# A change to a kernel

A Trainium2 kernel in raw Bass. Each change is traced through the code before it is run; then its result is given, and at the end why.

## The inputs

From the reference program:

~~~python
D_MODEL = 2048
BATCH = 1
SEQ = 256
DEPTH = 1
GRID_W = 64
CTX_LEN = 256
EPS = 1e-6
RWKV_HEADS = 16
RWKV_HEAD = 64
RWKV_DIM = RWKV_HEADS * RWKV_HEAD
DECAY_LORA = 96
AAA_LORA = 96
GATE_LORA = 256
N_DIR = 2
DECAY_SCALE = math.exp(-0.5)
LNX_EPS = 64e-5
MLA_HEADS = 16
Q_LORA = 512
KV_LORA = 512
QK_NOPE = 128
QK_ROPE = 64
V_HEAD = 128
ROPE_THETA = 10000.0
ATTN_SCALE = (QK_NOPE + QK_ROPE) ** -0.5
Q_BLOCK = 128
D_FF = 5632
CONV_W = 3
N_BRANCH = 2
RWKV_IN = 3 * RWKV_DIM + N_DIR * DECAY_LORA + N_DIR * AAA_LORA + GATE_LORA
MLA_IN = Q_LORA + KV_LORA + QK_ROPE
GATE_IN = N_BRANCH * D_MODEL
D_IN = RWKV_IN + MLA_IN + GATE_IN
RWKV_SPLITS = [RWKV_DIM, 2 * RWKV_DIM, 3 * RWKV_DIM,
               3 * RWKV_DIM + N_DIR * DECAY_LORA,
               3 * RWKV_DIM + N_DIR * (DECAY_LORA + AAA_LORA)]
DEPTH_2 = 2
D_POOL = D_MODEL // 2
D_ATTN = D_MODEL // 2
D_MIX = D_POOL + D_ATTN
POOL_WINDOWS = (2, 4, 8, 16)
N_POOL_GROUPS = len(POOL_WINDOWS)
O_POOL_V = 0
def setup_inputs(seed=0):
    out = dict(first_inputs(seed))
    for name, value in second_inputs(seed + 1).items():
        if name != "x":
            out[name + "_2"] = value
    return out
def setup_inputs(seed=0):
    import zlib
    import numpy as np
    out = dict(_drawn_inputs(seed))
    spreads = {}
    factors = {'norm_mix_pre': 4.66,
     'norm_mix_post': 8.0,
     'norm_ffn_pre': 6.715,
     'norm_ffn_post': 8.0,
     'rwkv_k_k': 46.211,
     'rwkv_k_a': 6.018,
     'rwkv_lnx_w': 38.494,
     'rwkv_lnx_b': 37.079,
     'mla_q_norm': 8.0,
     'mla_kv_norm': 8.0,
     'gate_b': 8.0,
     'ffn_conv_b': 8.0,
     'norm_w_2': 4.159,
     'pool_scale_2': 6.495,
     'q_norm_w_2': 8.0,
     'k_norm_w_2': 8.0,
     'lambda_q1_2': 3.711,
     'lambda_k1_2': 23.709,
     'lambda_k2_2': 7.969,
     'subln_w_2': 42.324}
    for name, (base, spread) in spreads.items():
        noise = np.random.default_rng([zlib.crc32(name.encode()), seed]).standard_normal(out[name].shape)
        drawn = base * np.exp(spread * noise) if base else spread * noise
        out[name] = __import__('jax').numpy.asarray(drawn.astype(out[name].dtype))
    for name, factor in factors.items():
        out[name] = (out[name] * factor).astype(out[name].dtype)
    return out
~~~

## The kernel

This version passes the check below. Parts that the changes do not touch are left out, as marked.

~~~python
from contextlib import ExitStack
import numpy as np
import concourse.bass as bass
from concourse import mybir
F32 = mybir.dt.float32
F32R = mybir.dt.float32r
ACT = mybir.ActivationFunctionType
ALU = mybir.AluOpType
AX = mybir.AxisListType
P = 128
D = 2048
DC = D // P
TOK = 256
T2 = 2 * TOK
N = 512
EPS = 1e-6
RW = 1024
LORA = 96
MLA0 = 3 * RW + 4 * LORA + 256
# ... lines 20 to 29 left out
HL = 4
LA = 3
# ... lines 32 to 38 stand in the diff
for _l in range(2):
    PHASES += [(f"poolv{_l}", 2, 16, 4, 3), (f"qkv{_l}", 2, 48, 12, 9), (f"poolg{_l}", 2, 16, 4, 3),
# ... lines 41 to 50 left out
C0, B0, D1 = _bases()
# ... lines 52 to 54 left out
RED_MID = RED_EARLY + 8 * RED_GATE + 4 * RED_WOUT
RED_ALL = RED_MID + 10 * RED_FFN
# ... lines 57 to 64 left out
VCOLS = _o
# ... lines 66 to 68 left out
COFF, _o = {}, 0
for _n, _w in CONST:
# ... lines 71 to 76 stand in the diff
    HOFF[_n] = _o
    _o += _w
# ... lines 79 to 81 left out
def constants():
# ... lines 83 to 98 left out
    put("eps", np.tile(np.array([[EPS, LNX_EPS]], np.float32), (P, 1)))
# ... lines 100 to 102 left out
    rot = np.zeros((P, P), np.float32)
# ... lines 104 to 118 left out
    first = [masks[0], masks[0].T]
# ... lines 120 to 129 left out
def head_constants():
    c = np.zeros((P, HCOLS), np.float32)
    half, row = np.arange(P) // 64, np.arange(P) % 32
    for i, n in enumerate("qk"):
        c[np.arange(P), HOFF["sum_" + n] + 2 * i + half] = 1
        c[:, HOFF["spread_" + n]:HOFF["spread_" + n] + P] = row[:, None] == 2 * i + half[None, :]
    c[:, HOFF["sum_o"]] = 1
    c[:, HOFF["spread_o"]:HOFF["spread_o"] + P] = (row == 0)[:, None]
    return c
def at(labels, label, it=0, base=0):
# ... lines 140 to 142 left out
        self.eng, self.sem, self.n, self.it, self.per, self.n0 = eng, sem, 0, 0, 0, 0
    def then(self, ins):
        ins.then_inc(self.sem, 1)
        self.n += 1
        self.eng.wait_ge(self.sem, self.it * self.per + self.n)
    def loop(self, it, per):
        self.it, self.per, self.n0 = it, per, self.n
# ... lines 150 to 152 left out
        self.it, self.per = 0, 0
def build(nc, A, out):
    ctx = ExitStack()
    with ctx:
        def sem(name):
            return ctx.enter_context(nc.semaphore(name))
        SBUF0 = 16512
        def sb(name, shape, kb, dt=F32):
            return nc.alloc_sbuf_tensor_at(name, shape, dt, offset=SBUF0 + int(kb * 1024))
        psum = ctx.enter_context(nc.psum_tensor("psum", [P, 8, 512], F32))
        PS = [psum[:, i, :] for i in range(8)]
        raw = sb("raw", [P, RAW, 2, N], 0)
        whi = sb("whi", [P, HL, N], 16, F32R)
        wlo = sb("wlo", [P, HL, N], 24, F32R)
# ... lines 167 to 173 stand in the diff
        vec = sb("vec", [P, VCOLS], 64.75)
        mod1 = sb("mod1", [P, 96, 2], 67)
        mod2 = sb("mod2", [P, 96, 2], 67.75)
        gain = sb("gain", [P, DC, 2], 68.5)
        cT = sb("cT", [P, 2, DC, 2], 68.75)
# ... lines 179 to 181 left out
        smx = sb("smx", [P, 16], 69.375)
# ... lines 183 to 193 stand in the diff
        cqlo = sb("cqlo", [P, 4, TOK], D0 + 84, F32R)
        kpe = sb("kpe", [P, T2], D0 + 88)
        oT = sb("oT", [P, 16, TOK], D0 + 90)
        ckv = sb("ckv", [P, 4, T2], D0 + 106)
        cq = sb("cq", [P, 4, TOK], D0 + 114)
        nsq1 = sb("nsq1", [P, 2, T2], D0 + 118)
        nrs1 = sb("nrs1", [P, T2], D0 + 122)
        nap1 = sb("nap1", [P, 3, T2], D0 + 124)
        ropet = sb("ropet", [P, 2, TOK], D0 + 135)
# ... lines 203 to 207 left out
        qpad = sb("qpad", [P, 2, TOK], D0 + 117)
# ... lines 209 to 277 left out
        x1 = sb("x1", [P, DC, TOK], D0 + 88)
# ... lines 279 to 281 left out
        ge = sb("ge", [P, 4, TOK], D0 + 4.25)
# ... lines 283 to 289 stand in the diff
        nrs6 = sb("nrs6", [P, T2], D0 + 74)
# ... lines 291 to 305 left out
        stmp = sb("stmp", [P, 2, T2], D0 + 96)
# ... lines 307 to 313 stand in the diff
        def H(name, rows=slice(0, P)):
            return hcon[rows, HOFF[name]:HOFF[name] + dict(HEAD_CONST)[name]]
        def V(name, i=0, n=1):
            return vec[:, VOFF[name] + i:VOFF[name] + i + n]
        def Vd(name, i, n=1):
            return vec[:, bass.ds(VOFF[name] + i, n)]
# ... lines 320 to 326 stand in the diff
        w_used = sem("w_used")
# ... lines 328 to 334 stand in the diff
        mod_ready = sem("mod_ready")
        sc_zero = sem("sc_zero")
        red_in = [sem(f"red_in{i}") for i in range(2)]
        red_done = sem("red_done")
        cond_in = sem("cond_in")
        cond_ready = sem("cond_ready")
# ... lines 341 to 348 stand in the diff
        n_f32 = sem("n_f32")
        n_hi = sem("n_hi")
        n_lo = sem("n_lo")
        dve_own = sem("dve_own")
        act_own = sem("act_own")
        mla_pe = sem("mla_pe")
# ... lines 355 to 361 stand in the diff
        MLA_ACT = ["exp0", "exp1", "exp2", "pT0", "exp3", "pT1", "pT2", "pT3"]
# ... lines 363 to 398 left out
        x1_in = sem("x1_in")
# ... lines 400 to 406 left out
        crow_in = sem("crow_in")
# ... lines 408 to 417 left out
        sg_done = sem("sg_done")
# ... lines 419 to 425 stand in the diff
        QK_HEADS = [0, 4, 1, 5, 2, 6, 3, 7]
# ... lines 427 to 447 left out
        nsq_of = [nsq0, nsq1, nsq1, nsq3, nsq3, nsq3, nsq6, nsq6]
        nrs_of = [nrs0, nrs1, nrs2, nrs3, nrs3, nrs3, nrs6, nrs6]
# ... lines 450 to 456 stand in the diff
        x2_keep = nc.dram_tensor("x2_keep", (P, DC, T2), F32, kind="Internal").ap()
        block = ctx.enter_context(nc.Block())
        @block.sync
        def _(sp):
            def seg(view, c0, lc0, nch):
                for r in range(nch // 2):
                    lc = lc0 + 2 * r
                    src = view(r)
                    c = c0 + lc
                    if not isinstance(c, int) or c >= 2 * RAW:
# ... lines 467 to 494 stand in the diff
                seg(cols(A["w_uq"], cq_, 384), C0["mla"] + it * 8, 4, 4)
            with sp.Fori(0, 4) as it:
                col = sp.snap(it * N + RW)
                seg(cols(w_in, col), C0["kv"] + it * 16, 0, 16)
            with sp.Fori(0, 2) as it:
                col = sp.snap(it * N)
# ... lines 501 to 503 left out
            with sp.Fori(0, 8) as it:
                col = sp.snap(it * N + GATE0)
                seg(cols(w_in, col), C0["gate"] + it * 16, 0, 16)
            for name, w in (("rproj", "w_rwkv_proj"), ("mproj", "w_mla_proj"), ("wout", "w_out")):
                n = 8 if name == "rproj" else 16
                with sp.Fori(0, 4) as it:
                    col = sp.snap(it * N)
# ... lines 511 to 517 left out
            with sp.Fori(0, 10) as it:
                c = C0["ffn"] + it * 48
                col, r0, r1 = sp.snap(it * N + N), sp.snap(it * N), sp.snap(it * N + 256)
# ... lines 521 to 524 left out
            for l in range(2):
                w = A["w_in_2"][l]
                def pairs(name, col0):
                    with sp.Fori(0, 2) as it:
                        col = sp.snap(it * N + col0)
                        seg(cols(w, col), C0[f"{name}{l}"] + it * 16, 0, 16)
                pairs("poolv", 0)
                with sp.Fori(0, 2) as it:
                    c = C0[f"qkv{l}"] + it * 48
                    cq_, ck, cv = sp.snap(it * N + 2048), sp.snap(it * N + 3072), sp.snap(it * N + 4096)
                    for i, col in enumerate((cq_, ck, cv)):
                        seg(cols(w, col), c, 16 * i, 16)
                pairs("poolg", 1024)
                pairs("attng", 5120)
# ... lines 539 to 553 stand in the diff
                        pool.wait_ge(red_done, 2 * m - 2)
                    pool.dma_start(red_raw[m % 2][:, :], A["w_adaT"][m // 2 * P:m // 2 * P + P, m % 2 * HALF:m % 2 * HALF + HALF]).then_inc(red_in[m % 2], 16)
            def ada_half(w, col, it, j, kh):
                c = 8 * j + kh
                if not isinstance(it, int) or it > 0 or c >= ADA_RAW:
                    pool.wait_ge(ada_used, 24 * it + c - ADA_RAW + 1 + 8 * ADA_HEAD)
# ... lines 560 to 566 stand in the diff
            pool.sem_inc(sh_free, 1)
# ... lines 568 to 650 left out
            pool.wait_ge(ada_used, 8 * (ADA_HEAD + 24))
# ... lines 652 to 654 left out
            pool.wait_ge(o_in, 16)
# ... lines 656 to 673 stand in the diff
                pool.dma_start(x2_keep, xall[:, :, :]).then_inc(x2_saved, 16)
                pool.wait_ge(x2_saved, 16 * l + 16)
                pool.wait_ge(n_lo, (3 + l) * DC + 8)
                pool.dma_start(pw[:, :, :, :], A["pool_w"][l].rearrange("g (k p) n -> p g k n", p=P)).then_inc(pw_in, 16)
                pool.wait_ge(pw_in, 16 * l + 16)
                pool.wait_ge(at_dve[l], 2 * len(AT_DVE[l]))
                pool.dma_start(xall[:, :, :], x2_keep).then_inc(x2_in, 16)
                pool.wait_ge(x2_in, 16 * l + 16)
        @block.tensor
        def _(pe):
            def ada_mm(kh, src):
                for kk in range(2):
                    for nh in range(2):
                        t = 32 * (2 * kk + nh)
                        mm = pe.matmul(PS[4][t:t + 32, 0:256], sc[:, 2 * kh + kk, :], src[:, kk, nh * 256:nh * 256 + 256],
                                       start=(kh == 0), stop=(kh == 7), tile_position=(0, t))
                mm.then_inc(ada_used, 1)
# ... lines 691 to 696 left out
            def ada_final(g, cond):
                pe.wait_ge(ada_out, g + 1)
                for m in range(4):
                    mm = pe.matmul(PS[4][:, 256 + 2 * m:258 + 2 * m], ada_sb[:, (m % 2) * P:(m % 2) * P + P],
                                   C("sel", 4 * cond + 2 * (m // 2), 4 * cond + 2 * (m // 2) + 2), start=True, stop=True)
                mm.then_inc(ada_fin, 1)
            def seg(c0, lc0, nch, b0, nblk, product, each=True, ready=None, between=None, parts=None):
                for k in range(nch):
                    slot = (lc0 + k) % HL
                    pe.wait_ge(w_lo, c0 + lc0 + k + 1)
                    if ready is not None:
                        pe.wait_ge(n_lo, ready + k + 1)
                    if parts and k % parts[1] == 0:
                        pe.wait_ge(s_lo, parts[0] + k // parts[1] + 1)
                    for m in range(nblk):
                        if k == 0 and callable(each):
                            each(m)
                        elif k == 0 and each:
                            pe.wait_ge(blk_free, b0 + m - 3)
                        pairs, dst, first = product(m, k, slot)
                        for i, (l, r) in enumerate(pairs):
                            mm = pe.matmul(dst, l, r, start=(k == 0 and i == 0 and first), stop=(k == nch - 1 and i == 2),
                                           skip_group_check=True)
                        if k == nch - 1 and m < nblk - 1:
                            mm.then_inc(blk_done, 1)
                    mm.then_inc(w_used, 1)
                    if between:
                        between(k)
            def rows(xhi, xlo, T, bank=0):
                def product(m, k, slot):
                    wh, wl = whi[:, slot, m * P:m * P + P], wlo[:, slot, m * P:m * P + P]
                    return [(wh, xhi(k)), (wh, xlo(k)), (wl, xhi(k))], PS[bank + m][:, 0:T], True
                return product
            h2 = rows(lambda k: hhi[:, :, k, :], lambda k: hlo[:, :, k, :], T2)
# ... lines 731 to 775 stand in the diff
                    return [(wh, ckvhi[:, k, :]), (wh, ckvlo[:, k, :]), (wl, ckvhi[:, k, :])], PS[m][:, :], True
                t = m - 2
                wh, wl = whi[:, slot, 256:512], wlo[:, slot, 256:512]
# ... lines 779 to 787 stand in the diff
                pe.matmul(PS[3][:, 0:TOK], rot, qraw[:, :], start=True, stop=True).then_inc(mla_pe, 1)
                def scores(u):
# ... lines 790 to 795 left out
                    pe.matmul(PS[u % 2][:, :], qpad[:, h, q0:q0 + P], kpe[:, :], start=False, stop=True).then_inc(mla_pe, 1)
                def turn(u):
# ... lines 798 to 800 left out
                    for kt in range(4):
                        tr = pe.transpose(PS[6][:, kt * P:kt * P + P], prob[:, u, kt * P:kt * P + P], ident)
# ... lines 803 to 1110 left out
            with pe.Fori(0, 10) as it:
                c, b = C0["ffn"] + it * 48, B0["ffn"] + it * 8
                seg(c, 0, 16, b, 4, f1, False, between=lambda k: k == 3 and pe.wait_ge(blk_free, b))
                down(c, 16, it, b)
                seg(c, 32, 16, b + 4, 4, f1_up, lambda m: pe.wait_ge(dn_free, it * 16 + 8 + m + 1),
# ... lines 1116 to 1128 stand in the diff
            for l in range(2):
                norm(DC, T2)
                hl = h2 if l == 0 else h1
                T = T2 if l == 0 else TOK
# ... lines 1133 to 1225 left out
                        seg(C0[f"{name}{l}"] + it * 16, 0, 16, B0[f"{name}{l}"] + it * 4, 4, hl)
# ... lines 1227 to 1239 stand in the diff
            def hi(c0, lcs, width=N):
                for lc in lcs:
                    c = c0 + lc
                    if lc % 2 == 0:
                        act.wait_ge(raw_in[(lc // 2) % RAW], 2 * c0 + 16 * (lc // 8 + 1))
                    if not isinstance(c, int) or c >= HL:
                        act.wait_ge(w_used, c - HL + 1)
                    act.activation(whi[:, lc % HL, 0:width], raw[:, (lc // 2) % RAW, lc % 2, 0:width], ACT.Copy).then_inc(w_hi, 1)
            def ada_take(g):
                act.wait_ge(ada_used, g * 8 + 8)
                act.activation(ada_sb[:, :], PS[4][:, 0:256], ACT.Copy).then_inc(ada_out, 1)
            def block_done(c_end, d0, m, nblk):
                if m < nblk - 1:
                    act.wait_ge(blk_done, d0 + m + 1)
# ... lines 1254 to 1310 stand in the diff
                d0 = D1["mla"] + it * 7
                hi(c, range(LA, 4))
                hi(c, range(4, 4 + LA), 384)
                act.wait_ge(n_lo, DC + 8)
                for m, dst in enumerate((k_sb[:, 0, :], k_sb[:, 1, :], v_sb[:, 0:2, :], v_sb[:, 2:4, :])):
                    if m == 3:
                        act.wait_ge(w_used, c + 4)
                    else:
                        act.wait_ge(blk_done, d0 + (1, 2, 4)[m])
                    act.activation(dst, PS[m][:, :], ACT.Copy).then_inc(blk_free, 1)
# ... lines 1321 to 1553 left out
            with act.Fori(0, 10) as it:
# ... lines 1555 to 1557 left out
                gelu(it + 1, c)
# ... lines 1559 to 1571 stand in the diff
                else:
                    norm(lambda k: xall[:, k, :], DC, T2, D, lambda k: act.wait_ge(blk_free, B0["out0"] + k + 1))
                split(DC, T2, nap6, lambda k: hhi[:, :, k, :], C0[f"poolv{l}"])
                T = T2 if l == 0 else TOK
# ... lines 1576 to 1660 left out
                act.wait_ge(w_used, C0[f"out{l}"])
                split_hi(mix[:, :, t0:T2], mixhi[:, :, t0:T2], lambda g: act.wait_ge(sg_done, 16 * l + 16), 2)
# ... lines 1663 to 1672 stand in the diff
            def lo(c0, lcs, width=N):
                for lc in lcs:
                    dve.wait_ge(w_hi, c0 + lc + 1)
                    dve.tensor_tensor(wlo[:, lc % HL, 0:width], raw[:, (lc // 2) % RAW, lc % 2, 0:width],
                                      whi[:, lc % HL, 0:width].bitcast(F32), ALU.subtract).then_inc(w_lo, 1)
            def reduced(n, cond, junk, acc=None):
                m, j = n // 2, n % 2
                dve.wait_ge(red_in[m % 2], 16 * (m // 2) + 16)
                if n >= 2:
                    dve.wait_ge(red_done, n - 1)
# ... lines 1683 to 1686 left out
            def ada_bias(g, mod, bias, n):
                dve.wait_ge(ada_fin, g + 1)
                dve.tensor_tensor(mod[:, bass.ds(n, 4), :], PS[4][:, 256:264].rearrange("p (m j) -> p m j", j=2),
                                  Vd(bias, n, 4).unsqueeze(2).to_broadcast([P, 4, 2]), ALU.add).then_inc(mod_ready, 1)
            nn, na = [0], [0]
            def norm_scale():
                rs = nrs_of[nn[0]]
                dve.wait_ge(n_std, nn[0] + 1)
                own.then(dve.reciprocal(rs[:, 0:nt_of[nn[0]]], rs[:, 0:nt_of[nn[0]]]))
                nn[0] += 1
                return rs
            def rest(T, buf, dst, upto_):
                while rest.n < upto_:
                    k = rest.n
                    dve.wait_ge(n_hi, k + 1)
                    d = rest.dst[k]
# ... lines 1703 to 1713 stand in the diff
                        dve.wait_ge(n_f32, i)
                    own.then(dve.tensor_tensor(buf[:, 0, 0:T], src(k), rs[:, 0:T], ALU.mult))
                    if T == T2:
                        own.then(dve.tensor_scalar(buf[:, 1 + i % 2, 0:TOK], buf[:, 0, 0:TOK], gain[:, k, 1:2], shift(k, 1), ALU.mult, ALU.add))
                        dve.tensor_scalar(buf[:, 1 + i % 2, TOK:T2], buf[:, 0, TOK:T2], gain[:, k, 0:1], shift(k, 0), ALU.mult, ALU.add).then_inc(n_f32, 1)
                    else:
                        dve.tensor_scalar(buf[:, 1 + i % 2, 0:T], buf[:, 0, 0:T], gain[:, k, 0:1], shift(k, 0), ALU.mult, ALU.add).then_inc(n_f32, 1)
                    rest.dst[i] = (lo_of(k), hi_of(k))
                    na[0] += 1
                    if after is not None and k >= 3:
# ... lines 1724 to 1730 stand in the diff
                    if i - rest.n >= 2:
                        rest(T, buf, None, i - 1)
                    if i >= 2:
                        dve.wait_ge(n_lo, i - 1)
                    dve.scalar_tensor_tensor(buf[:, 1 + i % 2, 0:T], src(k), g(k), rs[:, 0:T], ALU.mult, ALU.mult).then_inc(n_f32, 1)
# ... lines 1736 to 1739 left out
            dve.wait_ge(const_in, 48)
# ... lines 1741 to 1770 stand in the diff
                c = C0["mla"] + it * 8
                lo(c, range(LA, 4))
                lo(c, range(4, 4 + LA), 384)
                lo(c, range(4 + LA, 8), 384)
                lo(c, range(8, 8 + LA))
                dve.wait_ge(mla_pe, at(MLA_PE, "rot", it))
# ... lines 1777 to 1779 left out
                dve.tensor_tensor(qpad[64:P, 1, :], ropet[64:P, 0, :], ropet[64:P, 1, :], ALU.add).then_inc(mla_dve, 1)
# ... lines 1781 to 2168 left out
            for l in range(2):
# ... lines 2170 to 2173 left out
                T = T2 if l == 0 else TOK
# ... lines 2175 to 2296 left out
def layout(x):
# ... lines 2298 to 2302 left out
    vec = [fm(x["b_ada"][0]), fm(x["norm_mix_pre"][0]), fm(x["norm_mix_post"][0]), fm(x["norm_ffn_pre"][0]),
# ... lines 2304 to 2309 left out
    vec = np.ascontiguousarray(np.concatenate(vec, 1))
# ... lines 2311 to 2313 left out
    pvec = np.stack([fm(v).T for v in pair], 2)
    pvec = np.concatenate([pvec, np.zeros_like(pvec[:1])], 0)
    pvec2 = np.stack([fm(v).T for v in (x["rwkv_lnx_w"][0], x["rwkv_lnx_b"][0])], 2)
# ... lines 2317 to 2322 stand in the diff
    uq = x["mla_w_uq"][0].reshape(512, 8, 2, 192)
    uq = np.concatenate([uq[..., :128].reshape(512, 8, 256), uq[..., 128:].reshape(512, 8, 128)], 2).reshape(512, 8 * 384)
    ukv = x["mla_w_ukv"][0].reshape(512, 8, 2, 2, 128).transpose(0, 1, 3, 2, 4).reshape(512, 8 * 512)
# ... lines 2326 to 2332 stand in the diff
            "w_gate": x["ffn_w_gate"][0], "w_val": x["ffn_w_val"][0], "w_down": x["ffn_w_down"][0],
            "w_ada_2": np.ascontiguousarray(w_ada_2[:, :8 * N]), "w_adaT": np.ascontiguousarray(w_ada_2[:, 8 * N:].T), "cond": cond, "w_in_2": x["w_in_2"], "pool_w": x["pool_w_2"], "w_out_2": x["w_out_2"]}
def kernel(**inputs):
    import concourse.bacc as bacc
    from concourse.bass_utils import run_bass_kernel_spmd
# ... lines 2338 to 2344 stand in the diff
~~~

## The check

Each version is built for the chip and then run in the instruction-level simulator with its race detector on. The run must end, and the outputs must be finite and agree with the reference within bounds. A version can fail by a data race, a semaphore race, a deadlock, NaN or inf, wrong values, a read of memory that it has not written, or a refusal by the build. The simulator fills memory that was never written with NaN and refuses most reads of bytes that still belong to an earlier tile.

## Change 1, to the kernel above

~~~diff
--- before.py
+++ after.py
@@ -32,7 +32,7 @@
 ADA_RAW = 3
 ADA_HEAD = 8
 HALF = D // 2
-PHASES = [("ckv", 1, 16, 4, 3), ("cq", 1, 16, 4, 3), ("kpe", 1, 16, 1, 0), ("mla", 8, 8, 7, 7),
+PHASES = [("ckv", 1, 16, 4, 3), ("kpe", 1, 16, 1, 0), ("cq", 1, 16, 4, 3), ("mla", 8, 8, 7, 7),
           ("kv", 4, 16, 4, 3), ("r", 2, 16, 4, 3), ("lora", 1, 16, 4, 3), ("gl", 1, 16, 2, 1),
           ("rwkv", 8, 0, 0, 0), ("gate", 8, 16, 4, 3), ("rproj", 4, 8, 4, 3), ("mproj", 4, 16, 4, 3),
           ("wout", 4, 16, 4, 3), ("ffn0", 1, 32, 8, 6), ("ffn", 10, 48, 8, 18), ("ffn1", 1, 16, 0, 12)]
@@ -71,6 +71,7 @@
     COFF[_n] = _o
     _o += _w
 CCOLS = _o
+CFIRST = COFF["rot"]
 HEAD_CONST = [("sum_q", 32), ("sum_k", 32), ("sum_o", 32), ("spread_q", 128), ("spread_k", 128), ("spread_o", 128)]
 HOFF, _o = {}, 0
 for _n, _w in HEAD_CONST:
@@ -167,7 +168,7 @@
         ada_raw = [sb(f"ada_raw{i}", [P, 2, N], kb) for i, kb in enumerate((32, 36, 60.5))]
         red_raw = [sb(f"red_raw{i}", [P, HALF], 32 + 4 * i) for i in range(2)]
         red_sum = sb("red_sum", [P, 2, 2], 64.5)
-        ada_head = sb("ada_head", [P, 2, 8, 2, N], 70)
+        ada_head = sb("ada_head", [P, 8, 2, N], 70 + 64)
         ada_sb = sb("ada_sb", [P, 256], 40)
         sc = sb("sc", [P, DC, 32], 43)
         con = sb("con", [P, CCOLS], 45)
@@ -183,11 +184,10 @@
         D0 = 70
         hhi = sb("hhi", [P, 2, DC, TOK], D0 + 0, F32R)
         hlo = sb("hlo", [P, 2, DC, TOK], D0 + 32, F32R)
-        xrow = sb("xrow", [P, 4, D], D0 + 64)
         xT = sb("xT", [P, DC, T2], D0 + 96)
         nsq0 = sb("nsq0", [P, 2, T2], D0 + 128)
         nrs0 = sb("nrs0", [P, T2], D0 + 132)
-        nap0 = sb("nap0", [P, 3, T2], D0 + 64)
+        nap0 = sb("nap0", [P, 3, T2], 32)
         ckvhi = sb("ckvhi", [P, 4, T2], D0 + 64, F32R)
         ckvlo = sb("ckvlo", [P, 4, T2], D0 + 72, F32R)
         cqhi = sb("cqhi", [P, 4, TOK], D0 + 80, F32R)
@@ -283,7 +283,6 @@
         uhi = sb("uhi", [P, 4, TOK], D0 + 32, F32R)
         ulo = sb("ulo", [P, 4, TOK], D0 + 36, F32R)
         yffn = sb("yffn", [P, DC, TOK], D0 + 64)
-        crow = sb("crow", [P, 2, D], D0 + 0)
         xall = sb("xall", [P, DC, T2], D0 + 104)
         nap6 = sb("nap6", [P, 3, T2], D0 + 64)
         nsq6 = sb("nsq6", [P, 2, T2], D0 + 84)
@@ -307,7 +306,6 @@
         pw = sb("pw", [P, 4, 2, 256], D0 + 120)
         xp = sb("xp", [P, 2, 2, TOK + 32], D0 + 128)
         sw = sb("sw", [P, 2, 2, TOK + 32], D0 + 132.5)
-        orow = sb("orow", [P, 2, D], D0 + 0)
         def C(name, a=0, b=None):
             w = dict(CONST)[name]
             return con[:, COFF[name] + a:COFF[name] + (w if b is None else b)]
@@ -320,7 +318,7 @@
         ident, ones, bones, bmean, rot = C("ident"), C("ones"), C("bones"), C("bmean"), C("rot")
         cos, sin = C("cos"), C("sin")
         const_in = sem("const_in")
-        rows_in = sem("rows_in")
+        xT_in = [sem(f"xT_in{i}") for i in range(4)]
         raw_in = [sem(f"raw_in{i}") for i in range(RAW)]
         w_hi = sem("w_hi")
         w_lo = sem("w_lo")
@@ -328,7 +326,7 @@
         blk_done = sem("blk_done")
         blk_free = sem("blk_free")
         ada_in = [sem(f"ada_in{i}") for i in range(ADA_RAW)]
-        ada_hin = [sem(f"ada_hin{i}") for i in range(2)]
+        ada_hin = [sem(f"ada_hin{i}") for i in range(8)]
         ada_used = sem("ada_used")
         ada_out = sem("ada_out")
         ada_fin = sem("ada_fin")
@@ -341,8 +339,6 @@
         cond_st = sem("cond_st")
         cond_in2 = sem("cond_in2")
         sc_ready = sem("sc_ready")
-        tr_done = sem("tr_done")
-        tr_out = sem("tr_out")
         n_sq = sem("n_sq")
         n_mm = sem("n_mm")
         n_std = sem("n_std")
@@ -355,7 +351,6 @@
         mla_act = sem("mla_act")
         mla_dve = sem("mla_dve")
         rope_mm = sem("rope_mm")
-        x_saved = sem("x_saved")
         w_in = A["w_in"]
         MLA_PE = ["rot", "S0", "S1", "S2", "S3", "T0", "T1", "PV0", "T2", "T3", "PV1"]
         MLA_DVE = ["q", "nmx0", "nmx1", "pn0", "nmx2", "pn1", "nmx3", "pn2", "pn3", "o0", "o1"]
@@ -419,7 +414,7 @@
         at_pe = [sem(f"at_pe{l}") for l in range(2)]
         at_act = [sem(f"at_act{l}") for l in range(2)]
         at_dve = [sem(f"at_dve{l}") for l in range(2)]
-        fin_tr, fin_cp, out_st = sem("fin_tr"), sem("fin_cp"), sem("out_st")
+        out_st = sem("out_st")
         TILES = [[0, 1, 2, 3], [2, 3]]
         UNITS = [[(h, t) for h in range(4) for t in TILES[l]] for l in range(2)]
         last_of = lambda l, u: UNITS[l][u][1] == 3
@@ -450,7 +445,6 @@
         nt_of = [T2, T2, TOK, TOK, TOK, TOK, T2, T2]
         def like(buf, dst):
             return buf.rearrange("p (s t) -> p s t", t=TOK) if len(dst.shape) == 3 else buf
-        x_keep = nc.dram_tensor("x_keep", (P, DC, TOK), F32, kind="Internal").ap()
         rkv = nc.dram_tensor("rkv", (24, P, T2), F32, kind="Internal").ap()
         o_keep = nc.dram_tensor("o_keep", (P, 16, TOK), F32, kind="Internal").ap()
         cond_keep = nc.dram_tensor("cond_keep", (P, 2, D), F32, kind="Internal").ap()
@@ -467,28 +461,26 @@
                         sp.wait_ge(w_lo, c - 2 * RAW + 2)
                     slot = (lc // 2) % RAW
                     sp.dma_start(raw[:, slot, :, 0:src.shape[2]], src).then_inc(raw_in[slot], 16)
-            def cols(w, col, n=N):
-                return lambda r: w[256 * r:256 * r + 256, bass.ds(col, n)].rearrange("(a p) n -> p a n", p=P)
-            sp.dma_start(con[:, :], A["consts"]).then_inc(const_in, 16)
+            def cols(w, col, n=N, r0=0):
+                return lambda r: w[256 * (r + r0):256 * (r + r0) + 256, bass.ds(col, n)].rearrange("(a p) n -> p a n", p=P)
+            sp.dma_start(cT[:, :, :, :], A["cT"]).then_inc(const_in, 16)
             sp.dma_start(vec[:, :], A["vec"]).then_inc(const_in, 16)
-            sp.dma_start(cT[:, :, :, :], A["cT"]).then_inc(const_in, 16)
-            for t in range(2):
-                sp.dma_start(xrow[:, t, :], A["ctx"][P * t:P * t + P, :]).then_inc(rows_in, 16)
-                sp.dma_start(xrow[:, 2 + t, :], A["x"][P * t:P * t + P, :]).then_inc(rows_in, 16)
-            def ada_group(p, col, it=None):
+            sp.dma_start(con[:, 0:CFIRST], A["consts"][:, 0:CFIRST]).then_inc(const_in, 16)
+            def ada_group(g):
+                col = (g + 4) % ADA_HEAD * N
                 for kh in range(8):
-                    if it is not None:
-                        sp.wait_ge(ada_used, it * 16 + 8 * p - 15 + kh)
-                    sp.dma_start(ada_head[:, p, kh, :, :], A["w_ada"][256 * kh:256 * kh + 256, bass.ds(col, N)].rearrange("(a p) n -> p a n", p=P)).then_inc(ada_hin[p], 16)
-            for p in range(2):
-                ada_group(p, p * N)
-            with sp.Fori(1, ADA_HEAD // 2) as it:
-                c0, c1 = sp.snap(it * 2 * N), sp.snap(it * 2 * N + N)
-                ada_group(0, c0, it)
-                ada_group(1, c1, it)
-            seg(cols(w_in, MLA0 + 512), C0["ckv"], 0, 16)
+                    n = 8 * g + kh
+                    if n >= 8:
+                        sp.wait_ge(ada_used, n - 7)
+                    sp.dma_start(ada_head[:, kh, :, :], A["w_ada"][256 * kh:256 * kh + 256, col:col + N].rearrange("(a p) n -> p a n", p=P)).then_inc(ada_hin[kh], 16)
+            for g in range(5):
+                ada_group(g)
+            for r0, r1, g in ((0, 4, 5), (4, 6, 6), (6, 8, 7)):
+                seg(cols(w_in, MLA0 + 512, N, r0), C0["ckv"], 2 * r0, 2 * (r1 - r0))
+                ada_group(g)
+            sp.dma_start(con[:, CFIRST:CCOLS], A["consts"][:, CFIRST:CCOLS]).then_inc(const_in, 16)
+            seg(cols(A["w_kpe"], 0, P), C0["kpe"], 0, 16)
             seg(cols(w_in, MLA0), C0["cq"], 0, 16)
-            seg(cols(A["w_kpe"], 0, P), C0["kpe"], 0, 16)
             with sp.Fori(0, 8) as it:
                 cu, cq_ = sp.snap(it * N), sp.snap(it * 384)
                 seg(cols(A["w_ukv"], cu), C0["mla"] + it * 8, 0, 4)
@@ -539,15 +531,14 @@
                 with sp.Fori(0, 4) as it:
                     col = sp.snap(it * N)
                     seg(cols(A["w_out_2"][l], col), C0[f"out{l}"] + it * 16, 0, 16)
-            for t in range(2):
-                sp.wait_ge(fin_cp, 32)
-                sp.dma_start(out[P * t:P * t + P, :], orow[:, t, :]).then_inc(out_st, 16)
-            sp.wait_ge(out_st, 32)
+            for k0, k1 in ((0, 4), (4, 8), (8, 12), (12, 13), (13, 14), (14, 15), (15, 16)):
+                sp.wait_ge(blk_free, B0["out1"] + k1)
+                sp.dma_start(out[:, k0:k1, :], xall[:, k0:k1, TOK:T2]).then_inc(out_st, 16)
+            sp.wait_ge(out_st, 7 * 16)
         @block.gpsimd
         def _(pool):
-            pool.wait_ge(tr_out, DC)
-            pool.dma_start(x_keep, xT[:, :, TOK:T2]).then_inc(x_saved, 16)
-            pool.wait_ge(x_saved, 16)
+            for i in range(4):
+                pool.dma_start(xT[:, 4 * i:4 * i + 4, :], A["xT"][:, 4 * i:4 * i + 4, :]).then_inc(xT_in[i], 16)
             def reduce_in(n0, n1):
                 for m in range(n0 // 2, n1 // 2):
                     if m >= 2:
@@ -560,7 +551,6 @@
                 if not isinstance(it, int):
                     pool.sem_inc(pool_gate, 1)
                 pool.dma_start(ada_raw[c % ADA_RAW][:, :, :], A[w][256 * kh:256 * kh + 256, bass.ds(col, N)].rearrange("(a p) n -> p a n", p=P)).then_inc(ada_in[c % ADA_RAW], 16)
-            pool.wait_ge(ada_fin, ADA_HEAD)
             pool.wait_ge(mla_dve, 8 * len(MLA_DVE))
             pool.dma_start(o_keep, oT[:, :, :]).then_inc(o_saved, 16)
             pool.dma_start(cond_e[:, :, :], A["cond"]).then_inc(cond_in, 16)
@@ -656,18 +646,17 @@
             reduce_in(RED_EARLY + 4, RED_EARLY + 8 * RED_GATE + 4)
             pool.wait_ge(cond_in2, 16)
             pool.wait_ge(s_lo, 2 + 4)
-            pool.dma_start(x1[:, :, :], x_keep).then_inc(x1_in, 16)
+            pool.dma_start(x1[:, :, :], A["xT"][:, :, TOK:T2]).then_inc(x1_in, 16)
             pool.wait_ge(x1_in, 16)
             reduce_in(RED_EARLY + 8 * RED_GATE + 4, RED_ALL)
             pool.wait_ge(u_lo, 44)
-            for t in range(2):
-                pool.dma_start(crow[:, t, :], A["ctx_2"][P * t:P * t + P, :]).then_inc(crow_in, 16)
+            pool.wait_ge(red_done, RED_ALL)
+            pool.dma_start(xall[:, :, 0:TOK], A["ctx_2T"]).then_inc(crow_in, 16)
             pool.dma_start(hcon[:, :], A["hconsts"]).then_inc(hcon_in, 16)
             pool.wait_ge(hcon_in, 16)
-            pool.wait_ge(crow_in, 32)
+            pool.wait_ge(crow_in, 16)
             for l in range(2):
                 if l == 0:
-                    pool.wait_ge(tr_out, 2 * DC)
                     pool.wait_ge(x1_done, 2 * DC)
                 else:
                     pool.wait_ge(blk_free, B0["poolv1"])
@@ -731,45 +720,51 @@
             h1 = rows(lambda k: hhi[:, 1, k, :], lambda k: hlo[:, 1, k, :], TOK)
             nq = [0]
             nn = [0]
+            def norm_step(k, n, T):
+                pe.wait_ge(n_sq, nq[0] + 1)
+                if k == 0 and nn[0] > 0:
+                    pe.wait_ge(n_std, nn[0])
+                pe.matmul(PS[5][:, 0:T], ones, nsq_of[nn[0]][:, nq[0] % 2, 0:T], start=(k == 0),
+                          stop=(k == n - 1)).then_inc(n_mm, 1)
+                nq[0] += 1
+                nn[0] += k == n - 1
             def norm(n, T):
                 for k in range(n):
-                    pe.wait_ge(n_sq, nq[0] + 1)
-                    if k == 0 and nn[0] > 0:
-                        pe.wait_ge(n_std, nn[0])
-                    pe.matmul(PS[5][:, 0:T], ones, nsq_of[nn[0]][:, nq[0] % 2, 0:T], start=(k == 0),
-                              stop=(k == n - 1)).then_inc(n_mm, 1)
-                    nq[0] += 1
-                nn[0] += 1
+                    norm_step(k, n, T)
+            def head_group(g):
+                if g:
+                    pe.wait_ge(mod_ready, g)
+                for kh in range(8):
+                    pe.wait_ge(ada_hin[kh], 16 * g + 16)
+                    ada_mm(kh, ada_head[:, kh, :, :])
+            def head_final(g):
+                ada_final(g, 0)
             pe.wait_ge(const_in, 48)
-            pe.wait_ge(rows_in, 64)
-            for d in range(DC):
-                if d >= 2:
-                    pe.wait_ge(tr_out, d - 1)
-                for t in range(4):
-                    tr = pe.transpose(PS[6 + d % 2][:, t * P:t * P + P], xrow[:, t, d * P:d * P + P], ident)
-                tr.then_inc(tr_done, 1)
+            pe.wait_ge(sc_ready, 2)
+            head_group(0)
             norm(DC, T2)
-            pe.wait_ge(sc_ready, 2)
-            with pe.Fori(0, ADA_HEAD // 2) as it:
-                for p in range(2):
-                    g = it * 2 + p
-                    pe.wait_ge(ada_hin[p], it * 128 + 128)
-                    if p == 1:
-                        pe.wait_ge(mod_ready, g)
-                    for kh in range(8):
-                        ada_mm(kh, ada_head[:, p, kh, :, :])
-                    ada_final(g, 0)
-                pe.wait_ge(mod_ready, it * 2 + 2)
-            seg(C0["ckv"], 0, 16, 0, 4, h2, each=False, ready=0)
-            pe.wait_ge(blk_free, B0["cq"])
-            seg(C0["cq"], 0, 16, 0, 4, h1, each=False)
+            head_final(0)
+            for g in range(1, 5):
+                head_group(g)
+                head_final(g)
+            def shifts(k):
+                if k % 4 == 0 and k < 12:
+                    head_group(5 + k // 4)
+                if k % 4 == 1 and k < 12:
+                    head_final(5 + k // 4)
+            def key_steps(k):
+                if k == 2:
+                    pe.wait_ge(const_in, 64)
+                    pe.wait_ge(blk_free, B0["kpe"] + 1)
+                    pe.matmul(PS[6][:, 0:TOK], rot, kpe[:, TOK:T2], start=True, stop=True).then_inc(rope_mm, 1)
+                if 3 <= k < 7:
+                    norm_step(k - 3, 4, T2)
+            seg(C0["ckv"], 0, 16, 0, 4, h2, each=False, ready=0, between=shifts)
+            pe.wait_ge(mod_ready, ADA_HEAD)
+            seg(C0["kpe"], 0, 16, 0, 1, rows(lambda k: hhi[:, :, k, :], lambda k: hlo[:, :, k, :], T2, 4), each=False)
             pe.wait_ge(blk_free, B0["kpe"])
-            seg(C0["kpe"], 0, 16, 0, 1, h2, each=False)
-            norm(4, T2)
-            norm(4, TOK)
-            pe.wait_ge(blk_free, B0["mla"])
-            pe.matmul(PS[6][:, 0:TOK], rot, kpe[:, TOK:T2], start=True, stop=True).then_inc(rope_mm, 1)
-            pe.wait_ge(n_lo, DC + 8)
+            seg(C0["cq"], 0, 16, 0, 4, h1, each=False, between=key_steps)
+            pe.wait_ge(n_lo, DC + 4)
             def ukv(m, k, slot):
                 if m < 2:
                     wh, wl = whi[:, slot, m * P:m * P + P], wlo[:, slot, m * P:m * P + P]
@@ -779,9 +774,11 @@
                 xh, xl = ckvhi[:, k, t * P:t * P + P], ckvlo[:, k, t * P:t * P + P]
                 return [(xh, wh), (xh, wl), (xl, wh)], PS[2 + t // 2][:, (t % 2) * 256:(t % 2) * 256 + 256], t % 2 == 0
             uq = rows(lambda k: cqhi[:, k, :], lambda k: cqlo[:, k, :], TOK)
-            with pe.Fori(0, 8) as it:
+            for it in range(8):
                 pe.wait_ge(blk_free, B0["mla"] + it * 7)
-                seg(C0["mla"] + it * 8, 0, 4, 0, 6, ukv, each=False)
+                seg(C0["mla"] + it * 8, 0, 4, 0, 6, ukv, each=False, between=lambda k: it == 0 and k == 0 and norm(4, TOK))
+                if it == 0:
+                    pe.wait_ge(n_lo, DC + 8)
                 pe.wait_ge(blk_free, B0["mla"] + it * 7 + 4)
                 seg(C0["mla"] + it * 8, 4, 4, 0, 3, uq, each=False)
                 pe.wait_ge(blk_free, B0["mla"] + it * 7 + 7)
@@ -1116,13 +1113,6 @@
                     between=lambda k: k == 3 and pe.wait_ge(dn_free, it * 16 + 16))
             down(C0["ffn1"], 0, 10)
             pe.wait_ge(dn_free, 160 + 12)
-            pe.wait_ge(crow_in, 32)
-            for d in range(DC):
-                if d >= 2:
-                    pe.wait_ge(tr_out, DC + d - 1)
-                for t in range(2):
-                    tr = pe.transpose(PS[6 + d % 2][:, t * P:t * P + P], crow[:, t, d * P:d * P + P], ident)
-                tr.then_inc(tr_done, 1)
             norm(DC, TOK)
             pe.wait_ge(lam_pr, 1)
             pe.matmul(PS[7][:, 256:260], ones, lam[:, 0:4], start=True, stop=True).then_inc(lam_mm, 1)
@@ -1227,13 +1217,6 @@
                 xm = rows(lambda k: mixhi[:, k, t0:T2], lambda k: mixlo[:, k, t0:T2], T)
                 with pe.Fori(0, 4) as it:
                     seg(C0[f"out{l}"] + it * 16, 0, 16, B0[f"out{l}"] + it * 4, 4, xm, parts=(10 + 8 * l, 2))
-            pe.wait_ge(blk_free, B0["out1"] + 16)
-            for d in range(DC):
-                for t in range(2):
-                    i = 2 * d + t
-                    if i >= 2:
-                        pe.wait_ge(fin_cp, i - 1)
-                    pe.transpose(PS[6 + t][:, 0:P], xall[:, d, TOK + t * P:TOK + t * P + P], ident).then_inc(fin_tr, 1)
         @block.scalar
         def _(act):
             own = Own(act, act_own)
@@ -1254,57 +1237,62 @@
                 else:
                     act.wait_ge(w_used, c_end)
             nq, nn, na = [0], [0], [0]
+            def square(src, T, ready=None):
+                if ready:
+                    ready()
+                if nq[0] >= 2:
+                    act.wait_ge(n_mm, nq[0] - 1)
+                act.activation(nsq_of[nn[0]][:, nq[0] % 2, 0:T], src, ACT.Square).then_inc(n_sq, 1)
+                nq[0] += 1
+            def root(T, width):
+                act.wait_ge(n_mm, nq[0])
+                act.activation(nrs_of[nn[0]][:, 0:T], PS[5][:, 0:T], ACT.Sqrt, bias=C("eps", 0, 1), scale=1.0 / width).then_inc(n_std, 1)
+                nn[0] += 1
             def norm(src, n, T, width, ready=None):
-                sq, rs = nsq_of[nn[0]], nrs_of[nn[0]]
                 for k in range(n):
-                    if ready:
-                        ready(k)
-                    if nq[0] >= 2:
-                        act.wait_ge(n_mm, nq[0] - 1)
-                    act.activation(sq[:, nq[0] % 2, 0:T], src(k), ACT.Square).then_inc(n_sq, 1)
-                    nq[0] += 1
-                act.wait_ge(n_mm, nq[0])
-                act.activation(rs[:, 0:T], PS[5][:, 0:T], ACT.Sqrt, bias=C("eps", 0, 1), scale=1.0 / width).then_inc(n_std, 1)
-                nn[0] += 1
-            def split(n, T, buf, dst, after=None):
+                    square(src(k), T, ready and (lambda: ready(k)))
+                root(T, width)
+            def split(n, T, buf, dst, after=None, width=N, then=None):
                 for k in range(n):
                     act.wait_ge(n_f32, na[0] + 1)
                     act.activation(dst(k), like(buf[:, 1 + na[0] % 2, 0:T], dst(k)), ACT.Copy).then_inc(n_hi, 1)
                     na[0] += 1
                     if after is not None and k >= 2:
-                        hi(after, [LA + k - 2])
+                        hi(after, [LA + k - 2], width if LA + k - 2 >= 16 else N)
+                    if then:
+                        then(k)
             act.wait_ge(const_in, 48)
             act.wait_ge(sc_zero, 1)
             for j in range(2):
                 act.activation(sc[:, :, 2 * j:2 * j + 2], cT[:, j, :, :], ACT.Silu).then_inc(sc_ready, 1)
-            for d in range(DC):
-                act.wait_ge(tr_done, d + 1)
-                act.activation(xT[:, d, :], PS[6 + d % 2][:, :], ACT.Copy).then_inc(tr_out, 1)
-            norm(lambda k: xT[:, k, :], DC, T2, D, lambda k: act.wait_ge(tr_out, k + 1))
-            with act.Fori(0, ADA_HEAD) as it:
-                ada_take(it)
+            norm(lambda k: xT[:, k, :], DC, T2, D, lambda k: act.wait_ge(xT_in[k // 4], 16))
+            for g in range(5):
+                ada_take(g)
             hi(0, range(LA))
             c = C0["ckv"]
-            split(DC, T2, nap0, lambda k: hhi[:, :, k, :], c)
-            hi(c, range(LA + 14, 16 + LA))
-            act.wait_ge(x_saved, 16)
+            split(DC, T2, nap0, lambda k: hhi[:, :, k, :], c, P, lambda k: k % 4 == 2 and k < 12 and ada_take(5 + k // 4))
+            hi(c, range(LA + 14, 16 + LA), P)
             for m in range(4):
                 block_done(c + 16, D1["ckv"], m, 4)
                 act.activation(ckv[:, m, :], PS[m][:, :], ACT.Copy).then_inc(blk_free, 1)
+            c = C0["kpe"]
+            hi(c, range(LA, 16), P)
+            hi(c, range(16, 16 + LA))
+            act.wait_ge(w_used, c + 16)
+            act.activation(kpe[:, :], PS[4][:, :], ACT.Copy).then_inc(blk_free, 1)
             c = C0["cq"]
-            hi(c, range(LA, 16))
-            hi(c, range(16, 16 + LA), P)
+            for i in range(LA, 16):
+                hi(c, (i,))
+                if 3 <= i < 7:
+                    square(ckv[:, i - 3, :], T2, lambda: act.wait_ge(blk_free, B0["ckv"] + i - 2))
+                if i == 10:
+                    root(T2, 512)
+            hi(c, range(16, 16 + LA))
+            split(4, T2, nap1, lambda k: ckvhi[:, k, :])
             for m in range(4):
                 block_done(c + 16, D1["cq"], m, 4)
                 act.activation(cq[:, m, :], PS[m][:, 0:TOK], ACT.Copy).then_inc(blk_free, 1)
-            c = C0["kpe"]
-            hi(c, range(LA, 16), P)
-            hi(c, range(16, 16 + LA))
-            norm(lambda k: ckv[:, k, :], 4, T2, 512, lambda k: act.wait_ge(blk_free, B0["ckv"] + k + 1))
-            act.wait_ge(w_used, c + 16)
-            act.activation(kpe[:, :], PS[0][:, :], ACT.Copy).then_inc(blk_free, 1)
             norm(lambda k: cq[:, k, :], 4, TOK, 512, lambda k: act.wait_ge(blk_free, B0["cq"] + k + 1))
-            split(4, T2, nap1, lambda k: ckvhi[:, k, :])
             split(4, TOK, nap1, lambda k: cqhi[:, k, :])
             with act.Fori(0, 8) as it:
                 c = C0["mla"] + it * 8
@@ -1559,13 +1547,10 @@
                 hi(c, range(28 + LA, 48 + LA))
                 u_split(B0["ffn"] + it * 8 + 4)
             hi(C0["ffn1"], range(LA, 16 + LA))
-            for d in range(DC):
-                act.wait_ge(tr_done, DC + d + 1)
-                act.activation(xall[:, d, 0:TOK], PS[6 + d % 2][:, 0:TOK], ACT.Copy).then_inc(tr_out, 1)
             norm(lambda k: yffn[:, k, :], DC, TOK, D, lambda k: act.wait_ge(dn_free, 160 + k + 1))
             act.wait_ge(lam_mm, 1)
             act.activation(lam[:, 0:4], PS[7][:, 256:260], ACT.Exp).then_inc(lam_e, 1)
-            act.wait_ge(tr_out, 2 * DC)
+            act.wait_ge(crow_in, 16)
             for l in range(2):
                 if l == 0:
                     norm(lambda k: xall[:, k, :], DC, T2, D, lambda k: act.wait_ge(x1_done, DC + k + 1))
@@ -1663,10 +1648,6 @@
                 with act.Fori(0, 4 if l == 0 else 3) as it:
                     hi(C0[f"out{l}"] + it * 16, range(LA, 16 + LA))
             hi(C0["out1"] + 48, range(LA, 16))
-            for d in range(DC):
-                for t in range(2):
-                    act.wait_ge(fin_tr, 2 * d + t + 1)
-                    act.activation(orow[:, t, d * P:d * P + P], PS[6 + t][:, 0:P], ACT.Copy).then_inc(fin_cp, 1)
         @block.vector
         def _(dve):
             own = Own(dve, dve_own)
@@ -1703,11 +1684,13 @@
                     dve.tensor_tensor(d[0], like(buf[:, 1 + k % 2, 0:T], d[0]), d[1].bitcast(F32), ALU.subtract).then_inc(n_lo, 1)
                     rest.n += 1
             rest.n, rest.dst = 0, {}
-            def modulated(n, T, src, buf, rs, shift, hi_of, lo_of, after=None):
+            def modulated(n, T, src, buf, rs, shift, hi_of, lo_of, after=None, width=N, first=None):
                 for k in range(n):
                     i = na[0]
                     if i - rest.n >= 2:
                         rest(T, buf, None, i - 1)
+                    if first:
+                        first(k)
                     if i >= 2:
                         dve.wait_ge(n_lo, i - 1)
                     if i >= 1:
@@ -1724,7 +1707,7 @@
                         lo(after, [LA + k - 3])
                 rest(T, buf, None, na[0])
                 if after is not None:
-                    lo(after, [LA + n - 3])
+                    lo(after, [LA + n - 3], width if LA + n - 3 >= 16 else N)
             def gained(n, T, src, buf, rs, g, hi_of, lo_of):
                 for k in range(n):
                     i = na[0]
@@ -1741,30 +1724,38 @@
             dve.tensor_scalar(mu_keep[:, :], V("mu", 0, 30), -1.0, 1.0, ALU.mult, ALU.add)
             dve.tensor_scalar(mu_half[:, :], V("mu", 0, 30), 0.5, None, ALU.mult)
             rs = norm_scale()
-            with dve.Fori(0, ADA_HEAD) as it:
-                ada_bias(it, mod1, "b_ada", it * 4)
-            dve.wait_ge(mod_ready, ADA_HEAD)
+            for g in range(4):
+                ada_bias(g, mod1, "b_ada", 16 + 4 * g)
+            dve.wait_ge(mod_ready, 4)
             own.then(dve.scalar_tensor_tensor(gain[:, :, :], mod1[:, 16:32, :], 1.0, V("mix_pre", 0, 16).unsqueeze(2).to_broadcast([P, 16, 2]),
                                               ALU.add, ALU.mult))
             c = C0["ckv"]
-            lo(0, range(LA))
+            def shift_in(k):
+                if k % 4 == 0:
+                    ada_bias(4 + k // 4, mod1, "b_ada", k)
+                    dve.wait_ge(mod_ready, 5 + k // 4)
+                if k == 0:
+                    lo(c, range(LA))
             modulated(DC, T2, lambda k: xT[:, k, :], nap0, rs, lambda k, j: mod1[:, k, j:j + 1],
-                      lambda k: hhi[:, :, k, :], lambda k: hlo[:, :, k, :], c)
-            lo(c, range(LA + 14, 16 + LA))
-            c = C0["cq"]
-            lo(c, range(LA, 16))
-            lo(c, range(16, 16 + LA), P)
+                      lambda k: hhi[:, :, k, :], lambda k: hlo[:, :, k, :], c, P, shift_in)
+            lo(c, range(LA + 14, 16 + LA), P)
             c = C0["kpe"]
             lo(c, range(LA, 16), P)
             lo(c, range(16, 16 + LA))
-            rs = norm_scale()
+            c = C0["cq"]
+            for i in range(LA, 16):
+                lo(c, (i,))
+                if i == 6:
+                    dve.wait_ge(rope_mm, 1)
+                    dve.tensor_tensor(ropet[:, 0, :], kpe[:, TOK:T2], cos, ALU.mult)
+                    own.then(dve.tensor_tensor(ropet[:, 1, :], PS[6][:, 0:TOK], sin, ALU.mult))
+                    own.then(dve.tensor_tensor(kpe[:, TOK:T2], ropet[:, 0, :], ropet[:, 1, :], ALU.add))
+                if i == 11:
+                    rs = norm_scale()
             gained(4, T2, lambda k: ckv[:, k, :], nap1, rs, lambda k: V("kv_norm", k), lambda k: ckvhi[:, k, :], lambda k: ckvlo[:, k, :])
+            lo(c, range(16, 16 + LA))
             rs = norm_scale()
             gained(4, TOK, lambda k: cq[:, k, :], nap1, rs, lambda k: V("q_norm", k), lambda k: cqhi[:, k, :], lambda k: cqlo[:, k, :])
-            dve.wait_ge(rope_mm, 1)
-            dve.tensor_tensor(ropet[:, 0, :], kpe[:, TOK:T2], cos, ALU.mult)
-            own.then(dve.tensor_tensor(ropet[:, 1, :], PS[6][:, 0:TOK], sin, ALU.mult))
-            own.then(dve.tensor_tensor(kpe[:, TOK:T2], ropet[:, 0, :], ropet[:, 1, :], ALU.add))
             own.then(dve.memset(qpad[:, :, :], 0.0))
             with dve.Fori(0, 8) as it:
                 own.loop(it, 9)
@@ -2317,6 +2308,8 @@
     pvec2 = np.concatenate([np.zeros_like(pvec2[:1]), pvec2], 0)
     def two(a, b):
         return np.stack([a.reshape(DC, P).T, b.reshape(DC, P).T], 2)
+    def feature_major(a):
+        return np.ascontiguousarray(a.T.reshape(DC, P, -1).transpose(1, 0, 2))
     cT = np.ascontiguousarray(np.stack([two(x["c"], x["c_ctx"]), two(x["c_2"], x["c_ctx_2"])], 1))
     cond = np.tile(np.stack([x["c_2"].reshape(D), x["c_ctx_2"].reshape(D)])[None], (P, 1, 1))
     w_ada_2 = np.concatenate(list(x["w_ada_2"]), 1)
@@ -2326,7 +2319,7 @@
     w_in = x["w_in"][0]
     kpe = w_in[:, MLA0 + 1024:MLA0 + 1088]
     lora = lambda w: np.concatenate([w[0].transpose(1, 0, 2), np.zeros((LORA, 2, P), np.float32)], 2)
-    return {"consts": constants(), "hconsts": head_constants(), "vec": vec, "pvec": pvec, "pvec2": pvec2, "cT": cT, "x": x["x"][0], "ctx": x["ctx"][0], "ctx_2": x["ctx_2"][0],
+    return {"consts": constants(), "hconsts": head_constants(), "vec": vec, "pvec": pvec, "pvec2": pvec2, "cT": cT, "xT": feature_major(np.concatenate([x["ctx"][0], x["x"][0]], 0)), "ctx_2T": feature_major(x["ctx_2"][0]),
             "w_ada": x["w_ada"][0], "w_in": w_in, "w_kpe": np.ascontiguousarray(np.concatenate([kpe, kpe], 1)),
             "w_uq": np.ascontiguousarray(uq), "w_ukv": np.ascontiguousarray(ukv), "w2": lora(x["rwkv_w2"]), "a2": lora(x["rwkv_a2"]),
             "g2": x["rwkv_g2"][0], "w_rwkv_proj": x["w_rwkv_proj"][0], "w_mla_proj": x["w_mla_proj"][0], "w_out": x["w_out"][0],
@@ -2338,7 +2331,7 @@
     arrays = layout({k: np.asarray(v) for k, v in inputs.items()})
     nc = bacc.Bacc("TRN2", target_bir_lowering=False, num_devices=1)
     A = {k: nc.dram_tensor(f"in_{k}", a.shape, F32, kind="ExternalInput").ap() for k, a in arrays.items()}
-    out = nc.dram_tensor("out", (TOK, D), F32, kind="ExternalOutput").ap()
+    out = nc.dram_tensor("out", (P, DC, TOK), F32, kind="ExternalOutput").ap()
     build(nc, A, out)
     r = run_bass_kernel_spmd(nc, [{f"in_{k}": a for k, a in arrays.items()}], core_ids=[0])
-    return r.results[0]["out"].reshape(1, TOK, D)
+    return np.ascontiguousarray(r.results[0]["out"].reshape(P, DC, TOK).transpose(2, 1, 0)).reshape(1, TOK, D)
~~~

### Trace

**1. The hunks in order.**
- PHASES: `kpe` before `cq`, moving C0, B0, D1.
- `CFIRST` splits the constants at `rot`.
- `ada_head` becomes 8 slots of 4 KiB at 134, that is D0+64..96.
- `xrow`, `crow`, `orow` go; `nap0` moves to 32..38.
- Semaphores: `xT_in` x4, `ada_hin` x8; `rows_in`, `tr_*`, `x_saved`, `fin_*` go.
- SP: split constant load, per-slot ada groups interleaved with `ckv` weights, direct output from `xall`.
- Pool: direct loads of `xT`, `x1`, `xall[:, :, 0:TOK]`; `ada_fin` wait gone.
- PE: ada groups inside `ckv`, `kpe` into PS[4], rope and key norm inside `cq`, `for it in range(8)`, transposes gone.
- ACT and DVE: matching reorder, with a width argument.
- Host: feature-major inputs and output.

**2. Phase counters.** C0 is ckv 0, kpe 16, cq 32, mla 48. B0 is 0, 4, 5, 9. ACT increments `blk_free` four times for ckv, once for kpe, four for cq, in that order. `blk_done` gets 3, 0, 3. All agree.

**3. Constants.** `const_in` receives cT, vec and con[0:CFIRST], giving 48, and the rest later, giving 64. Could the fourth DMA meet somebody's wait for 48? SP issues it after `ada_group(7)`, whose last wait is `ada_used` 63-7 = 56. That needs PE past its own 48, past `sc_ready` 2 (ACT after 48), and past `mod_ready` (DVE after 48). Every printed waiter is through. `rot` is first read after `pe.wait_ge(const_in, 64)`, and DVE reads cos and sin after `rope_mm`. Whether `sel` and `eps` stand before `rot` in CONST is in omitted lines; `constants()` puts eps just above rot.

**4. Ada slots.** Load n goes into slot n%8 after `ada_used >= n-7`, the increment of chunk n-8. For n=8 the wait is 1; for n=63 it is 56. PE waits `ada_hin[kh] >= 16g+16` with one DMA in flight per semaphore, as the Trainium skill's DMA page demands. Columns: g=0 reads 4N, biased into mod1[16:20]; g=3 ends at 32; g=4 reads column 0 into mod1[0:4]. The gain needs 16..32 and waits for `mod_ready` 4.

**5. PS[4] across groups.** `head_group(g)` waits `mod_ready` g, so DVE's read of 256:264 is over; `ada_final` waits `ada_out`, so ACT's read is over. The norm between group 0 and its final uses PS[5]. The ckv sums open in PS[0..3] are other banks, so the start flags of PS[4] cannot clear them.

**6. Is there a cycle among the interleaved loops?** RAW is 4 (16 KiB of raw) and HL is 4.
- DVE k=0: bias(4), `mod_ready` 5, lo of 0..2. Needs `ada_fin` 5, which ACT's first five takes allow before `hi(0, range(LA))`.
- DVE k=4 needs `ada_fin` 6. By then `n_lo` is 3 and `w_lo` 4. PE finishes chunk 0 and runs group 5 (SP had needed only `ada_used` 40). ACT at k=2 has `n_f32` 3, does hi(3) without a `w_used` wait, and takes group 5. PE finishes chunk 1 and final 5. DVE proceeds.
- DVE k=8 needs `ada_fin` 7. `n_lo` is 7, `w_lo` 8. ACT k=6 does hi(7) with `w_used` 4, then the take after PE chunk 4; SP needed `w_lo` 4 and `ada_used` 48. PE final follows chunk 5, needing `n_lo` 6.
- DVE k=12 needs `ada_fin` 8. SP needed `w_lo` 8 before group 7. ACT k=10 does hi(11) with `w_used` 8; group 7 follows chunk 8; final follows chunk 9, needing `n_lo` 10 where 11 is present.
No cycle.

**7. Weight widths.** Split k=15 does hi(16) with width P, then 17 and 18 with P; DVE mirrors this with LA+n-3 = 16 and 17, 18. kpe 3..15 use P, 16..18 are cq at full width. `raw_in[0]` for chunk 16 is awaited at 48, met by chunks 0, 8 and 16. The view offset is `256*(r+r0)` with lc0 = 2*r0, correct for 0, 4, 6.

**8. kpe in PS[4].** PE waits `mod_ready` 8 first, so bias(7) has left the bank. ACT copies after `w_used` 32. cq writes PS[0..3] after `blk_free` 4. At cq k=2 PE waits `blk_free` 5; ACT supplied chunks 32..34 before that copy, so there is no block. DVE reads kpe and PS[6] after `rope_mm`.

**9. Key norm in cq.** ACT squares at i=3..6. The third waits `n_mm` 17, from PE's step after chunk 3, whose hi and lo are already done; the fourth waits 18, from chunk 4. Root at i=10 waits `n_mm` 20, from chunk 6. DVE's `norm_scale` at i=11 waits `n_std` 2, set before ACT hi(11). PE's first step waits `n_std` 1. `nn[0] += k == n - 1` advances only on the last.

**10. Entering mla.** DVE gains the keys, then lo of mla 0..2; ACT has done hi 16..18 before its split, so both meet. PE waits `n_lo` 20 and `blk_free` 9, does chunk 0, then the query norm in PS[5] with ACT's squares. DVE needs `n_std` 3, then gains. PE blocks on chunk 3 until ACT leaves its split, which needs nothing from PE. `n_lo` 24 is then awaited before `uq`. The rest of the unrolled PE body is partly omitted; the printed waits take an integer `it`.

**11. Overlaps.**
- `nap0` at 32..38 shares with `ada_raw` and `red_raw`. Pool's first use of either stands behind `mla_dve` 88, so dropping the `ada_fin` wait opens nothing.
- `ada_head` D0+64..96 ends where xT begins. ckvhi, ckvlo, cqhi, cqlo and kpe follow `w_used` values beyond the last ada matmul.
- `ckv` at D0+106 lies in xT. ACT writes it after `blk_done`, issued at k=15 behind `n_lo` 16, so DVE's xT reads are over; no DMA saves xT any more.
- `nap1` covers nsq0 and xT, both finished by then.

**12. Context load into xall.** The DMA writes D0+104.. after `u_lo` 44 and `red_done` RED_ALL, earlier than the old ACT copy, which followed `dn_free` 172. What remains in that interval is the down projection: ulo and uhi at D0+32..40 and yffn at D0+64..80, outside the range. x1 ends at D0+104 exactly. The post-FFN norm buffers previously ran after the same halves were filled, so they are elsewhere. Omitted lines may hold another tenant; the printed ones show none. ACT waits `crow_in` 16, and Pool waits it before saving xall.

**13. Output.** SP waits `blk_free` B0["out1"]+k1 before each slice, the same per-chunk meaning that the second-layer norm uses for out0. Seven DMAs give 112. The host transpose (P, DC, TOK) to (TOK, DC, P) restores feature d*128+p. `feature_major` is its inverse, with ctx in the first 256 tokens, matching TOK:T2 for x.

**14. Weighing.** No fault found. The riskiest new access is the early DMA into `xall[:, :, 0:TOK]`, closed by `pool.wait_ge(red_done, RED_ALL)` with `u_lo` 44; next is the ada interleave, closed by the counts of step 6. The forecast is a pass, with residual doubt on the CONST order and the unseen tenants.

Verdict before the run: it passes the check (chance of passing: 80 in 100).

### Result

The version passed the check. It also gave the right result on a Trainium2 chip.

## Why change 1 passed

A near version failed with a data race:

~~~text
RaceCondition: Single-core race (core 0)
WRITE(nsq1_85) without proper synchronization with prior op WRITE(qpad_94) which is DVE instruction #113, but this WRITE is only synchronized with DVE instructions through #109.
Prior Instruction I-19355 : DVE Memset out=[dt.float32@qpad_94_set:[[512, 128], [1, 512]]] mode=Const constant=0  update:S[dve_own]++1
Current Instruction I-14821 : ACT Activation wait:S[n_mm]>=15 out=[dt.float32@nsq1_85_set:[[1024, 128], [1, 512]]] in=[dt.float32@ckv_83_set:[[2048, 128], [1, 512]], 0, 1, 0] func=ActivationFunctionType.Square  update:S[n_sq]++1
~~~

From that version to this one:

~~~diff
--- before.py
+++ after.py
@@ -1743,5 +1743,4 @@
             lo(c, range(LA, 16), P)
             lo(c, range(16, 16 + LA))
-            own.then(dve.memset(qpad[:, :, :], 0.0))
             c = C0["cq"]
             for i in range(LA, 16):
@@ -1758,4 +1757,5 @@
             rs = norm_scale()
             gained(4, TOK, lambda k: cq[:, k, :], nap1, rs, lambda k: V("q_norm", k), lambda k: cqhi[:, k, :], lambda k: cqlo[:, k, :])
+            own.then(dve.memset(qpad[:, :, :], 0.0))
             with dve.Fori(0, 8) as it:
                 own.loop(it, 9)
~~~

The fragile place is memory shared by three tenants. `nsq1` fills D0+118..122, `cq` D0+114..118 and `qpad` D0+117..119, so `qpad` covers the last chunk of `cq` and half of the first `nsq1` slot. The change moves the key squares into ACT's `cq` loop at `3 <= i < 7`. They must precede the zeroing of `qpad`.

In this version `own.then(dve.memset(qpad[:, :, :], 0.0))` follows the third `norm_scale()` and `gained(4, TOK, ...)`. That `norm_scale()` waits `n_std` 3, which ACT posts after `n_mm` 24. All eight squares and their matmuls are then over. The `n_hi` waits in `rest` cover the reads of `cq`.

The near version put the memset before the DVE `cq` loop. The message names it, #113, against the square waiting `n_mm` 15, which is the first key square (nq = 16, slot 0). Before it, ACT's `hi` of chunk 35 waits `w_used` 32, which implies only `w_lo` 32. Three more `lo` instructions, then the memset, fit "only synchronized with DVE instructions through #109". The deciding rule comes from code and message: two writes to shared bytes by different engines need a semaphore path. The early zeros under `cq` chunk 3 would likely be overwritten too (not run).

The trace in hindsight. Steps 6, 9 and 10 decided the forecast: their counts recompute (for example the third key square waits `n_mm` 17, the root 20), and step 10 follows the query norm through `n_std` 3. The gap is in step 11, whose overlap list leaves out `qpad` against `nsq1` and `cq`, the pair on which the near version failed; the order that protects it was never stated. Steps 3, 10 and 12 rested partly on left-out lines: the place of `sel` and `eps` in CONST, the rest of the unrolled MLA body, and other tenants under `xall`. The pass settles these for the checker, and the right result on the chip agrees.

To carry over. When norm or weight work is moved between phases, list every buffer whose bytes overlap the moved writes, including a one-time memset, and find the semaphore wait that orders each pair across engines.
